# A change to a kernel

A Trainium2 kernel in raw Bass. Each change is traced through the code before it is run; then its result is given, and at the end why.

## The inputs

From the reference program:

~~~python
D_MODEL = 2048
BATCH = 1
SEQ = 256
DEPTH = 1
GRID_W = 64
CTX_LEN = 256
Q_BLOCK = 128
HEAD_DIM = 128
BRANCH_W = 512
N_BRANCHES = 4
MIX_W = N_BRANCHES * BRANCH_W
A_HEADS = 4
A_KV_HEADS = 2
B_HEADS = 4
NA_KH = 8
NA_KW = 16
C_HEADS = 4
C_KV_HEADS = 2
WINDOW = 128
D_HEADS = 4
MLA_KV_RANK = 512
MLA_NOPE = 128
MLA_ROPE = 64
MLA_V = 128
MLA_QK = MLA_NOPE + MLA_ROPE
ROPE_THETA = 10000.0
EPS = 1e-6
IN_SPLITS = (
    A_HEADS * HEAD_DIM, A_KV_HEADS * HEAD_DIM, A_KV_HEADS * HEAD_DIM, BRANCH_W,
    B_HEADS * HEAD_DIM, B_HEADS * HEAD_DIM, B_HEADS * HEAD_DIM, BRANCH_W,
    C_HEADS * HEAD_DIM, C_KV_HEADS * HEAD_DIM, C_KV_HEADS * HEAD_DIM, BRANCH_W,
    D_HEADS * MLA_QK, MLA_KV_RANK, MLA_ROPE, BRANCH_W,
)
IN_COLS = sum(IN_SPLITS)
PLE_DIM = 256
SSM_HEAD_DIM = 64
SSM_INNER = D_MODEL
SSM_HEADS = SSM_INNER // SSM_HEAD_DIM
SSM_GROUPS = 4
SSM_STATE = 128
SSM_CONV = 4
SSM_CHUNK = 128
SSM_HPG = SSM_HEADS // SSM_GROUPS
ATT_HEAD_DIM = 64
FFN_CONV = 3
def setup_inputs(seed=0):
    out = dict(first_inputs(seed))
    for name, value in second_inputs(seed + 1).items():
        if name != "x":
            out[name + "_2"] = value
    return out
def setup_inputs(seed=0):
    import zlib
    import numpy as np
    out = dict(_drawn_inputs(seed))
    spreads = {}
    factors = {'ctx': 3.539,
     'norm_g': 8.0,
     'b_ada': 8.0,
     'a_q_g': 8.0,
     'a_k_g': 8.0,
     'b_q_g': 8.0,
     'b_k_g': 8.0,
     'b_rpb': 8.0,
     'c_q_g': 8.0,
     'c_k_g': 8.0,
     'c_sink': 8.0,
     'd_q_g': 8.0,
     'd_k_g': 8.0,
     'd_kv_g': 8.0,
     'd_w_uk': 6.962,
     'attn_norm_g_2': 3.142,
     'conv_b_2': 28.072,
     'd_skip_2': 200.0,
     'ssm_norm_g_2': 37.776,
     'q_norm_g_2': 67.683,
     'k_norm_g_2': 8.0,
     'sinks_2': 200.0,
     'ffn_norm_g_2': 13.317,
     'ffn_conv_b_2': 13.267,
     'ple_norm_g_2': 200.0,
     'ple_post_g_2': 200.0}
    for name, (base, spread) in spreads.items():
        noise = np.random.default_rng([zlib.crc32(name.encode()), seed]).standard_normal(out[name].shape)
        drawn = base * np.exp(spread * noise) if base else spread * noise
        out[name] = __import__('jax').numpy.asarray(drawn.astype(out[name].dtype))
    for name, factor in factors.items():
        out[name] = (out[name] * factor).astype(out[name].dtype)
    return out
~~~

## The kernel

This version passes the check below. Parts that the changes do not touch are left out, as marked.

~~~python
from contextlib import ExitStack
import numpy as np
import concourse.bass as bass
from concourse import mybir
F32 = mybir.dt.float32
FR = mybir.dt.float32r
I32 = mybir.dt.int32
ALU = mybir.AluOpType
ACT = mybir.ActivationFunctionType
AX = mybir.AxisListType.X
P = 128
D = 2048
NT = 2
# ... lines 14 to 24 left out
JOBS1 = [(512, 512, 4, 0), (0, 512, 2, None), (1024, 512, 2, None),
# ... lines 26 to 28 left out
PCW = 2624
JOBS2 = ([(5152, 512, "T"), (5120, 32, "N")] + [(c, 512, "T") for c in range(5664, 8224, 512)]
         + [(c, 512, "F") for c in range(2048, 5120, 512)] + [(c, 512, "T") for c in range(0, 2048, 512)])
# ... lines 32 to 34 left out
def shape_constants():
# ... lines 36 to 46 left out
    for off, n in ((K_ROPEH, 64), (K_ROPER, 32)):
        f = n // 2
        inv = (np.float32(10000.0) ** (-np.arange(f, dtype=np.float32) / np.float32(f))).astype(np.float32)
        for t in range(NT):
# ... lines 51 to 53 left out
            c[:, off + 2 * n * t:off + 2 * n * t + n] = np.cos(ang)
            c[:, off + 2 * n * t + n:off + 2 * n * (t + 1)] = np.sin(ang)
# ... lines 56 to 77 left out
def build(nc, a, out):
    ctx = ExitStack()
    with ctx:
# ... lines 81 to 89 left out
        XH, XL = XHL[:, 0, :], XHL[:, 1, :]
        TMP = at("tmp", 51032, [P, 2, 512])
# ... lines 92 to 107 left out
        PX = at("px", 35840, [P, NT, IN1])
        PC = at("pc", 20480, [P, NT, PCW])
        RPB = [PX[0:64, h // 2, 2560 + 896 * (h % 2):3456 + 896 * (h % 2)].rearrange("p (r c) -> p r c", r=7)
               for h in range(4)]
        SQ = at("sq1", 49792, [P, 1024])
        RT = at("rope_tmp", 25728, [P, 4, 384])
# ... lines 114 to 124 left out
        RTAB = at("rope_tab", 51800, [P, 256])
# ... lines 126 to 134 left out
        Z = at("z", 12288, [P, NT, D])
# ... lines 136 to 173 left out
        PXH, PXL = at("p_hi", 49152, [P, 512], FR), at("p_lo", 49664, [P, 512], FR)
# ... lines 175 to 177 left out
        bank = [ctx.enter_context(nc.psum_tensor(f"bank{i}", [P, 512], F32)) for i in range(8)]
# ... lines 179 to 200 left out
        evac = sem("evac")
# ... lines 202 to 209 left out
        sc_done = sem("scores_done")
# ... lines 211 to 219 left out
        ht_copied = sem("heads_t_copied")
# ... lines 221 to 261 left out
        N_IN1, J_IN1 = 0, 8
        N_KV, J_KV = N_IN1 + 15 * 8, J_IN1 + 15
        N_O1, J_O1 = N_KV + 4, J_KV + 2
# ... lines 265 to 273 left out
        def banks_of(j):
            return bank[0:4] if j % 2 == 0 else bank[4:8]
# ... lines 276 to 283 left out
        def kv_banks(j):
            return banks_of(j + 1)
# ... lines 286 to 305 left out
        def tiles_of(phase):
            if phase == "in1":
                return [[(a["w_in"], 256 * g, 2, c, w) for g in range(8)] for c, w, _, _ in JOBS1]
            if phase == "kv":
                return [[(a[x], 256 * g, 2, 0, 512) for g in range(2)] for x in ("d_w_uk", "d_w_uv")]
            if phase == "o1":
                return [[(a["w_out"], 256 * g, 2, c, 512) for g in range(8)] for c in range(0, D, 512)]
            if phase == "in2":
                return [[(a["w_in_2"], 0, 16, c, w)] if w == 32 else
                        [(a["w_in_2"], 256 * g, 2, c, w) for g in range(8)] for c, w, _ in JOBS2]
            if phase == "o2":
                return [[(a["w_out_2"], 256 * g, 2, c, 512) for g in range(16)] for c in range(0, D, 512)]
            if phase == "dn":
                return [[(a["w_down_2"], 256 * g, 2, c, 512) for g in range(22)] for c in range(0, D, 512)]
            if phase == "pp":
                return [[(a["w_ple_proj_2"], 0, 2, c, 512)] for c in range(0, D, 512)]
            if phase == "pg":
# ... lines 323 to 327 left out
        for n, (jj, g) in enumerate(IN1_ORDER):
            TILES.append(floats(IN1_T[jj][g]))
            if g == 7:
                LAST[n] = J_IN1 + jj
        for first, jobs in ((N_KV, KV_T), (N_O1, O1_T),
# ... lines 333 to 335 left out
            for job in jobs:
                TILES.extend(floats(t) for t in job)
                LAST[len(TILES) - 1] = J_IN1 + len(LAST)
        assert N_END == len(TILES)
        QKV_JOBS = {1: "A", 4: "B", 8: "C"}
        GATE_JOBS = {2: "A", 6: "B", 9: "C"}
# ... lines 342 to 346 left out
        KVH = {"A": 2, "B": 4, "C": 2, "D": 4}
        COL = {"A": A0, "B": B0, "C": C0, "D": D0}
        PCC = {"A": 0, "B": 512, "C": 1536, "D": 2048}
        OCOL = {"A": 0, "B": 512, "C": 1024, "D": 1536}
        GCOL = {"A": 1024, "B": 3072, "C": 4608, "D": DG}
        SSQ = {"A": 48, "B": 96, "C": 136, "D": 72}
# ... lines 353 to 356 left out
        def kd(tt):
            return PX[:, tt % 2, 768 * (tt // 2):768 * (tt // 2) + 768].rearrange("p (h d) -> p h d", h=4)
        def vd(tt):
            return PX[:, tt, CKV:CKV + 512] if tt < 2 else PC[:, tt - 2, 2048:2560]
        def value1(m, h, blk):
# ... lines 362 to 364 left out
            if blk < 2:
                return PC[:, blk, PCC[m] + KVH[m] * P + j * P:PCC[m] + KVH[m] * P + (j + 1) * P]
            c = COL[m] + 512 + KVH[m] * P + j * P
            return PX[:, blk - 2, c:c + P]
        def key_rows(m, j, blk, lo, n):
            if m == "D":
                return kd((blk + 2) % 4)[:, j, lo:lo + n]
            if blk < 2:
                return PC[:, blk, PCC[m] + j * P + lo:PCC[m] + j * P + lo + n]
            c = COL[m] + 512 + j * P + lo
            return PX[:, blk - 2, c:c + n]
        def query_rows(m, h, t, lo, n):
            hd = 192 if m == "D" else P
            c = COL[m] + h * hd + lo
            return PX[:, t, c:c + n]
        QTS = {"A": QT, "B": QT, "C": QTR, "D": QTD}
# ... lines 381 to 385 left out
        def key_group(m, j, lo, n, dst):
            return [key_rows(m, j, blk, lo, n) for blk in range(4)], dst
# ... lines 388 to 430 left out
        ROUNDS = {
# ... lines 432 to 434 left out
            R_KV: [([PX[:, t, CKV + k * P:CKV + (k + 1) * P] for t in range(NT)]
                    + [PC[:, t, 2048 + k * P:2048 + (k + 1) * P] for t in range(NT)],
# ... lines 437 to 445 left out
        def _(sp):
            def load(n, dst, src, slot, first=False):
                if not first:
                    sp.wait_ge(lo_ready, n - (RING - 1))
                sp.dma_start(dst, src).then_inc(w_in[slot], 16)
# ... lines 451 to 474 left out
            for n in range(6, N_KV):
# ... lines 476 to 479 left out
            for first, jobs in ((N_KV, KV_T), (N_O1, O1_T), (N_IN2, IN2_T), (N_O2, O2_T), (N_PP, PP_T)):
# ... lines 481 to 502 left out
        def _(g):
# ... lines 504 to 509 left out
            def roots(col, n, size, ready=None):
# ... lines 511 to 516 left out
                own(nc.gpsimd.tensor_scalar(s, s, 1.0 / size, EPS, ALU.mult, ALU.add))
# ... lines 518 to 521 left out
            def roots_h():
# ... lines 523 to 525 left out
                own(nc.gpsimd.tensor_tensor(v[:, :, 0:2], v[:, :, 0:2], v[:, :, 2:4], ALU.add))
                s = ST[:, 40:42]
                own(nc.gpsimd.tensor_tensor(s.rearrange("p (t j) -> p t j", j=1), v[:, :, 0:1], v[:, :, 1:2], ALU.add))
                own(nc.gpsimd.tensor_scalar(s, s, 1.0 / D, EPS, ALU.mult, ALU.add))
# ... lines 530 to 539 left out
            own(nc.gpsimd.tensor_scalar(ST[:, 32:34], ST[:, 32:34], 1.0 / D, EPS, ALU.mult, ALU.add))
# ... lines 541 to 547 left out
            g.dma_start(RTAB[:, :], a["const"][:, K_ROPEH:K_ROPEH + 256]).then_inc(s_tabh, 16)
            own(nc.gpsimd.memset(PX[0:64, :, 2560:4352], 0.0))
# ... lines 550 to 552 left out
            g.dma_start(rpb_dram.rearrange("p (t c) -> p t c", t=NT), PX[0:64, :, 2560:4352]).then_inc(s_rpb, 16)
            roots(SSQ["A"], 16, P)
            roots(SSQ["B"], 24, P)
# ... lines 556 to 565 left out
            own(nc.gpsimd.tensor_scalar(dq, dq, 1.0 / 192, EPS, ALU.mult, ALU.add))
            nc.gpsimd.tensor_tensor(dq, dq, half[:, 0:8], ALU.pow).then_inc(s_dqr, 1)
            roots(36, 4, 512)
            g.wait_ge(tile_used, N_KV)
# ... lines 570 to 613 left out
        def _(act):
# ... lines 615 to 623 left out
            def copy(dst, src):
                return nc.scalar.activation(dst, src, ACT.Copy)
            def phase(first, end, copy_out, later=None, moving=None, begin=None):
                for n in range(begin or first + 2, end + 2):
                    if moving is not None and n - 2 - first < len(ROUNDS[moving]):
                        one_round(moving, n - 2 - first)
                    split(n)
                    if n - 2 in LAST:
                        act.wait_ge(tile_used, n - 1)
                        copy_out(LAST[n - 2])
                    for back in range(3, 14):
                        if later and n - back in LAST and n - back >= first:
                            later(LAST[n - back], back)
# ... lines 637 to 639 left out
            def one_round(first, k):
                r, (_, pieces, place) = first + k, ROUNDS[first][k]
                act.wait_ge(tr, r + 1)
                if pieces[0][3] is not None and r % 2 == 1:
                    if r >= 2:
                        act.wait_ge(xl_ready, r - 1)
                    for c0, c1, scale, shift in pieces:
                        ins = nc.scalar.activation(TMP[:, 1, c0:c1], round_bank(r)[:, c0:c1], ACT.Identity, scale=scale,
                                                   bias=shift)
                    own(ins)
                    copy(XH[:, place:place + 512], TMP[:, 1, :]).then_inc(xh_ready, 1)
                    return
                for c0, c1, scale, shift in pieces:
                    dst, src = (PXH if first == R_PP else XH)[:, place + c0:place + c1], round_bank(r)[:, c0:c1]
                    if scale is None:
                        ins = copy(dst, src)
                    elif shift is None:
                        ins = nc.scalar.activation(dst, src, ACT.Copy, scale=scale)
                    else:
                        ins = nc.scalar.activation(dst, src, ACT.Identity, scale=scale, bias=shift)
# ... lines 660 to 669 stand in the diff
                        if t == 0 or k < 3:
                            own(ins)
                    if k == 3:
                        ins.then_inc(sums, 1)
                return f
            def groups(first, todo, b0=6):
                for k, (src, dst) in enumerate(todo, first):
                    act.wait_ge(ht, k + 1)
                    n = dst.shape[0]
                    b = bank[b0 + k % 2][0:n, :]
                    if len(dst.shape) == 3:
                        b = b.rearrange("p (a c) -> p a c", a=dst.shape[1])
                    copy(dst, b).then_inc(ht_copied, 1)
            def prob(u, s_of, width, nh, sink, buf):
                act.wait_ge(nm_ready, u + 1)
                if u >= 2:
                    act.wait_ge(pt_done, u - 1)
                for i in range(nh):
                    ins = nc.scalar.activation(buf[:, u % 2, i * width:(i + 1) * width],
                                               score_bank(u)[:, i * width:(i + 1) * width], ACT.Exp,
# ... lines 690 to 739 left out
            split(8)
            def out_in1(j):
                c, w, nt, pc = JOBS1[j - J_IN1]
                if j == J_IN1:
                    act.wait_ge(s_modc, 4)
                if j == J_IN1 + 5:
                    act.wait_ge(s_rpb, 16)
                if j == J_IN1 + 10:
                    act.wait_ge(s_gcols, 1)
                for tt in range(nt):
                    dst = PX[:, tt, c:c + w] if tt < NT else PC[:, tt - NT, pc:pc + w]
                    ins = copy(dst, banks_of(j)[tt][:, 0:w])
                ins.then_inc(evac, 1)
            def gate_exp(m, k):
                act.wait_ge(sums, k)
                nc.scalar.activation(SQ[:, :].rearrange("p (t n) -> p t n", t=NT),
                                     PX[:, :, GCOL[m]:GCOL[m] + 512], ACT.Tanh, scale=0.5).then_inc(se_exp, 1)
            def later_in1(j, back):
                m = GATE_JOBS.get(j - J_IN1)
# ... lines 759 to 765 stand in the diff
            def attend1(first, end, begun=False):
                if not begun:
                    prob1(first)
                for u in range(first, end):
                    if u + 1 < end:
                        prob1(u + 1)
                    copy_pt(u, PT)
                    if 2 <= u <= 5:
                        one_round(R_KV, u - 2)
                    if u == 6:
                        gate_exp("D", 5)
                    for k in GROUPS_AT.get(u, ()):
                        groups(k, GROUPS1[k:k + 1])
            groups(0, GROUPS1[0:4])
            attend1(0, 8)
            def out_kv(j):
                if j == J_KV:
                    act.wait_ge(o_done, 8)
                    for tt in range(4):
                        ins = copy(kd(tt)[:, :, 0:P], kv_banks(j)[tt][:, :].rearrange("p (h d) -> p h d", h=4))
                else:
                    for tt in range(2, 4):
                        ins = copy(vd(tt), kv_banks(j)[tt][:, :])
                ins.then_inc(evac, 1)
            def later_kv(j, back):
                if j == J_KV and back == 3:
                    groups(4, GROUPS1[4:10], 2)
            phase(N_KV, N_O1 - 1, out_kv, later_kv)
# ... lines 794 to 796 left out
            out_kv(J_KV + 1)
# ... lines 798 to 807 left out
            phase(N_O1, N_IN2, gate_rows, later_o1, R_O1)
            job_squares(J_O1, JUNK)(J_O1 + 3, 3)
            def out_in2(j):
                c, w, kind = JOBS2[j - J_IN2]
                b = banks_of(j)
                if j == J_IN2:
                    act.wait_ge(rstd, 7)
                if kind == "N":
                    copy(DTF[0:32, :], b[0][0:32, 0:256]).then_inc(dt_rows, 1)
                    return
                if kind == "F":
# ... lines 819 to 822 left out
                for t in range(NT):
                    if c < 2048:
                        dst = Z[:, t, c:c + w]
                    elif c < 7200:
                        dst = Q2[:, t, c - 5152:c - 5152 + w]
                    else:
                        dst = KV2[:, t, c - 7200:c - 7200 + w]
                    ins = nc.scalar.activation(dst, b[t][:, 0:w], ACT.Copy, scale=ST[:, 40 + t:41 + t])
                ins.then_inc(evac, 1)
            def later_in2(j, back):
                c, w, kind = JOBS2[j - J_IN2]
                if w == 32 and back == 3:
                    act.wait_ge(dt_t, 1)
                    for t in range(NT):
                        ins = nc.scalar.activation(DTR[:, t, :], banks_of(j)[1][:, 32 * t:32 * t + 32], ACT.Copy,
# ... lines 838 to 843 left out
                    act.wait_ge(s_dt_v, 1)
                    own(nc.scalar.activation(DT_E, DT_T, ACT.Exp))
                    nc.scalar.activation(DT_EA, S2[:, 32:64], ACT.Exp)
                    nc.scalar.activation(DT_L, DT_E, ACT.Ln, bias=1.0).then_inc(s_dt_a, 1)
                if w == 32 and back == 6:
                    act.wait_ge(s_ang, 1)
                    nc.scalar.activation(SIN, ANG, ACT.Sin)
                    nc.scalar.activation(COS, ANG2, ACT.Sin).then_inc(s_sin, 1)
                if c < 2048 and back == 3:
                    act.wait_ge(evac, j + 1)
                    if c:
                        act.wait_ge(z_done, c // W)
                    nc.scalar.activation(ZE[:, :, :], Z[:, :, c:c + W], ACT.Tanh, scale=0.5).then_inc(se_exp, 1)
                if kind == "F" and back == 5:
                    q = (c - 2048) // W
                    act.wait_ge(xb_ready, q + 1)
                    if q >= 2:
                        act.wait_ge(cv_used, q - 1)
                    for i in range(4):
                        k = 4 * q + i
# ... lines 864 to 870 stand in the diff
            for n in range(N_IN2 + 2, N_IN2 + 5):
                split(n)
            one_round(R_IN2, 6)
            one_round(R_IN2, 7)
            def decay(b):
                act.wait_ge(seg_ps, b + 1)
                if b >= 3:
                    act.wait_ge(y_mm, b - 2)
                nc.scalar.activation(m_ring(b), bank[b % 4][:, :].rearrange("p (h l) -> p h l", h=4),
                                     ACT.Exp).then_inc(seg_e, 1)
            def states_step(i):
                if i == 5:
                    act.wait_ge(s_dt_v, 3)
                    nc.scalar.activation(DEC, DL, ACT.Exp)
                    nc.scalar.activation(E1, CS[:, 32:64], ACT.Exp).then_inc(s_dt_a, 1)
                if i == 6:
                    act.wait_ge(s_hs, 16)
                if 6 <= i < 15:
                    groups(HT_XS + i - 6, XS_GROUPS[i - 6:i - 5])
                if i in (22, 23):
# ... lines 891 to 896 left out
            phase(N_IN2, NZ, out_in2, later_in2, begin=N_IN2 + 5)
            for n in range(NZ + 2, N_O2 + 2):
                phase(N_IN2, n - 1, out_in2, later_in2, begin=n)
# ... lines 900 to 966 left out
            phase(N_O2, N_PP, lambda j: None, later_o2, R_O2)
# ... lines 968 to 978 left out
            GB, UB = banks_of(J_UP), banks_of(J_UP + 1)
# ... lines 980 to 1021 left out
            phase(N_DN + 2, N_PG, lambda j: None, later_dn, begin=N_DN + 9)
# ... lines 1023 to 1036 left out
            def out_pg(j):
                if j > J_PG:
                    act.wait_ge(evac, j)
                for t in range(NT):
                    ins = nc.scalar.activation(SG[:, t, :], banks_of(j)[t][:, :], ACT.Tanh, scale=ST[:, 42 + t:43 + t])
                ins.then_inc(se_exp, 1)
            phase(N_PG, N_END, out_pg, begin=N_PG + 7)
        @block.vector
        def _(dve):
            own = Chain(dve, v_own)
            tt_, ts_, stt = nc.vector.tensor_tensor, nc.vector.tensor_scalar, nc.vector.scalar_tensor_tensor
            def lo(n, slot, size):
                dve.wait_ge(hi_ready, n + 1)
                tt_(wlo[:, slot, 0:size], raw[:, slot, 0:size], whi[:, slot, 0:size].bitcast(F32),
                    ALU.subtract).then_inc(lo_ready, 1)
# ... lines 1052 to 1054 left out
            def phase(first, end, copy_out=None, later=None, moving=None, begin=None):
                for n in range(begin or first + 2, end + 2):
                    if moving is not None and (moving in (R_O1, R_O2)) <= n - 2 - first < len(ROUNDS[moving]):
                        one_round(moving, n - 2 - first)
                    split(n)
                    for gate_no in GATE_AT.get(n - 1, ()):
                        gate_tile(gate_no)
                    if n == N_IN1 + 77:
                        gate_columns()
                    if copy_out and n - 2 in LAST:
                        dve.wait_ge(tile_used, n - 1)
                        copy_out(LAST[n - 2])
                    for back in range(3, 14):
                        if later and n - back in LAST and n - back >= first:
                            later(LAST[n - back], back)
# ... lines 1070 to 1072 left out
            def one_round(first, k):
                r, (_, pieces, place) = first + k, ROUNDS[first][k]
                dve.wait_ge(xh_ready, r + 1)
                if pieces[0][3] is not None and r % 2 == 0:
                    if r >= 2:
                        dve.wait_ge(xl_ready, r - 1)
                    for c0, c1, scale, shift in pieces:
                        ins = ts_(TMP[:, r % 2, c0:c1], round_bank(r)[:, c0:c1], scale, shift, ALU.mult, ALU.add)
                    own(ins)
                if pieces[0][3] is not None:
                    tt_(XL[:, place:place + 512], TMP[:, r % 2, :], XH[:, place:place + 512].bitcast(F32),
                        ALU.subtract).then_inc(xl_ready, 1)
                    return
                xh, xl = (PXH, PXL) if first == R_PP else (XH, XL)
                for c0, c1, scale, _ in pieces:
                    lo_, hi_ = xl[:, place + c0:place + c1], xh[:, place + c0:place + c1].bitcast(F32)
                    src = round_bank(r)[:, c0:c1]
                    if scale is None:
                        ins = tt_(lo_, src, hi_, ALU.subtract)
                    else:
                        ins = stt(lo_, src, scale, hi_, ALU.mult, ALU.subtract)
                ins.then_inc(xl_ready, 1)
            def silu_from_tanh(t, x):
                own(stt(t, t, 1.0, x, ALU.add, ALU.mult))
                return ts_(x, t, 0.5, None, ALU.mult)
            def heads3(ap, nh):
                return ap.rearrange("p (h d) -> p h d", h=nh)
            def per_head(col, nh, hd):
                return ST[:, col:col + nh].rearrange("p (h d) -> p h d", d=1).to_broadcast([P, nh, hd])
            def over_heads(ap, nh):
                return ap.rearrange("p (h d) -> p h d", h=1).to_broadcast([P, nh, ap.shape[1]])
            def squares(src, col, scratch):
                nh, hd = src.shape[1], src.shape[2]
                q = heads3(scratch[:, 0:nh * hd], nh)
                own(tt_(q, src, src, ALU.mult))
                own(nc.vector.tensor_reduce(ST[:, col:col + nh], q, AX, ALU.add))
            def scale_heads(src, col, gains):
                h = 0
                for n, gain in gains:
                    for k in range(h, h + n):
# ... lines 1113 to 1129 stand in the diff
            nc.vector.tensor_copy(CT.rearrange("p (k w) -> p w k", w=2),
                                  bank[4][:, 0:32].rearrange("p (w k) -> p w k", w=2))
            dve.wait_ge(s_ones, 1)
            nc.vector.tensor_copy(CT32[:, :, 0:2].rearrange("p k w -> p w k"),
                                  bank[4][:, 0:32].rearrange("p (w k) -> p w k", w=2)).then_inc(s_ctc, 1)
            dve.wait_ge(s_xrs, 1)
            for t in range(NT):
                ts_(H0N[:, t, :], H0N[:, t, :], ST[:, 32 + t:33 + t], None, ALU.mult)
            dve.wait_ge(rstd, 1)
            for t in range(NT):
                ins = ts_(CX[:, t, :], CX[:, t, :], ST[:, 34 + t:35 + t], None, ALU.mult)
            ins.then_inc(xn_ready, 1)
            dve.wait_ge(s_colp, 1)
            nc.vector.tensor_copy(COLS[:, 0:124], bank[5][:, 0:124])
            ts_(COLS[:, 128:224], bank[5][:, 128:224], 0.5, None, ALU.mult)
            own(nc.vector.tensor_copy(COLS[:, 224:256], bank[5][:, 224:256]))
            own(ts_(COLS[:, 80:104], COLS[:, 80:104], 0.5, None, ALU.mult))
            dve.sem_inc(s_cols, 1)
            def mod_columns(i):
                dve.wait_ge(s_modc, i + 1)
# ... lines 1150 to 1153 left out
                own(tt_(sb, b[:, 0], pair(MCOL_B[:, 16 + 4 * i:20 + 4 * i]), ALU.add))
                tt_(bb, b[:, 1], pair(MCOL_B[:, 4 * i:4 * i + 4]), ALU.add)
                own(stt(sb, sb, 1.0, pair(COLS[:, 4 * i:4 * i + 4]), ALU.add, ALU.mult))
# ... lines 1157 to 1172 left out
            def gate_tile(g):
                c, k = g // 8, 2 * (g % 8)
                dve.wait_ge(gw_in[g % 2], 16 * (g // 2 + 1))
                for i in range(2):
# ... lines 1177 to 1179 left out
                    else:
                        ins = stt(GACC[c][:, :], w, s, GACC[c][:, :], ALU.mult, ALU.add)
                    own(ins)
                dve.sem_inc(gw_used, 1)
            def gate_columns():
                dve.wait_ge(s_gc, 1)
                own(tt_(GCOLS, bank[7][:, 0:32].rearrange("p (k w) -> p k w", w=2)[:, :, 0], GCOL_B, ALU.add))
                dve.sem_inc(s_gcols, 1)
            gains = {"A": (G1B[:, 0:128], G1B[:, 128:256]), "B": (G1B[:, 256:384], G1B[:, 384:512]),
                     "C": (G1B[:, 512:640], G1B[:, 640:768]), "D": (G1D[:, 0:192], G1D[:, 192:384])}
            def qk_parts(m):
                nk = KVH[m]
                if m == "D":
                    return ([(heads3(PX[:, t, D0:D0 + 768], 4), 4, SSQ[m] + 4 * t, t) for t in range(NT)]
                            + [(kd(tt), 0, SSQ[m] + 8 + 4 * tt, tt if tt < NT else None) for tt in range(4)])
                return ([(heads3(PX[:, t, COL[m]:COL[m] + 512 + nk * P], 4 + nk), 4, SSQ[m] + (4 + nk) * t, t)
                         for t in range(NT)]
                        + [(heads3(PC[:, t, PCC[m]:PCC[m] + nk * P], nk), 0, SSQ[m] + (4 + nk) * NT + nk * t, None)
                           for t in range(NT)])
            def head_squares(m, i):
                src, _, col, _ = qk_parts(m)[i]
                squares(src, col, SQ)
            def head_scale(m, i):
# ... lines 1203 to 1214 stand in the diff
            def negmax(u, nh, width, scale, masked, nsink):
                dve.wait_ge(sc_done, u + 1)
                if masked is not None:
                    cols, mask = masked
                    own(tt_(cols, cols, mask, ALU.add))
                own(nc.vector.tensor_reduce(MX[:, u % 4, 0:nh],
                                            score_bank(u)[:, :].rearrange("p (h k) -> p h k", h=nh), AX, ALU.max))
                if nsink is None:
                    ts_(NM[:, u % 4, 0:nh], MX[:, u % 4, 0:nh], -scale, None, ALU.mult).then_inc(nm_ready, 1)
                    return
                own(stt(NM[:, u % 4, 0:nh], MX[:, u % 4, 0:nh], -scale, nsink, ALU.mult, ALU.min))
                tt_(MX[:, u % 4, 0:nh], NM[:, u % 4, 0:nh], nsink, ALU.subtract).then_inc(nm_ready, 1)
            def denominator(u, nh, sink):
                dve.wait_ge(ex_done, u + 1)
                if sink:
                    own(tt_(SM[:, u % 4, 0:nh], SM[:, u % 4, 0:nh], ES[:, u % 4, 0:nh], ALU.add))
                own(nc.vector.reciprocal(RS[:, u % 4, 0:nh], SM[:, u % 4, 0:nh]))
                dve.wait_ge(pv_done, u + 1)
            def scores1(u):
                m, h, t = UNITS1[u]
                s = bank[u % 2]
                masked = None
                if m == "B":
# ... lines 1238 to 1242 left out
            def output1(u):
                m, h, t = UNITS1[u]
                denominator(u, 1, m == "C")
                stt(O1[:, t, OCOL[m] + h * P:OCOL[m] + (h + 1) * P], output_bank(u)[:, 0:P], RS[:, u % 4, 0:1],
                    PX[:, t, GCOL[m] + h * P:GCOL[m] + (h + 1) * P], ALU.mult, ALU.mult).then_inc(o_done, 1)
            def key_scale(h, tts):
                for tt in tts:
                    k = kd(tt)[:, h, :]
                    col = SSQ["D"] + 8 + 4 * tt + h
                    ins = stt(k, k, ST[:, col:col + 1], gains["D"][1], ALU.mult, ALU.mult)
                own(ins)
            def key_rope(pair, t):
                rope(kd(t)[:, 2 * pair:2 * pair + 2, P:192], RTABD[:, 64 * t:32 + 64 * t],
                     RTABD[:, 32 + 64 * t:64 + 64 * t], RT)
# ... lines 1257 to 1279 left out
                        dve.sem_inc(kd_ready, 1)
                if end == 32:
                    one_round(R_O1, 0)
                output1(end - 1)
            LATENT = [PX[:, tt, CKV:CKV + 512] if tt < 2 else PC[:, tt - 2, 2048:2560] for tt in range(4)]
            def later_in1(j, back):
                jj = j - J_IN1
                if jj in QKV_JOBS:
                    m = QKV_JOBS[jj]
                    if back == 3:
                        if m == "A":
                            dve.wait_ge(s_tabh, 7 * 16)
                        dve.wait_ge(evac, j + 1)
                    if back in (3, 4):
                        head_squares(m, back - 3)
                    if back == 5:
                        head_squares(m, 2)
                        head_squares(m, 3)
                        dve.sem_inc(sums, 1)
                    if back == 8:
# ... lines 1300 to 1307 stand in the diff
                        dve.sem_inc(hd_ready, 1)
                if jj == 11:
                    if back == 3:
                        dve.wait_ge(evac, j + 1)
                    if back in (5, 6):
                        head_squares("D", back - 5)
                    if back == 6:
                        dve.sem_inc(s_dq, 1)
                    if back == 9:
                        dve.wait_ge(s_dqr, 1)
                        dve.wait_ge(s_tab, 6 * 16)
                    if back in (9, 11):
                        head_scale("D", (back - 9) // 2)
                    if back in (10, 12):
                        head_rope("D", (back - 10) // 2)
                    if back == 12:
                        dve.sem_inc(hd_ready, 1)
                if jj in GATE_JOBS and back == 5:
                    gate(GATE_JOBS[jj], 2 + MIX.index(GATE_JOBS[jj]))
                if jj == 13:
                    if back == 3:
                        dve.wait_ge(evac, j + 1)
                    if back in (3, 4, 5, 6):
                        squares(heads3(LATENT[back - 3], 1), 36 + back - 3, SQ)
                    if back == 6:
                        dve.sem_inc(sums, 1)
                    if back == 9:
                        dve.wait_ge(rstd, 5)
# ... lines 1336 to 1342 stand in the diff
                src = PX[:, tt, DROPE:DROPE + 64] if tt < 2 else PC[:, tt - 2, 2560:2624]
                ins = nc.vector.tensor_copy(kd(tt)[:, :, P:192], over_heads(src, 4))
            own(ins)
            dve.wait_ge(s_bm, 16 * 16)
            for t in range(NT):
                v = BM[:, t].rearrange("p h r c -> p (h r) c")
                ins = stt(v, v, 1.0 / S128, over_heads(BMK[:, :], 16), ALU.mult, ALU.add)
            own(ins)
            own(ts_(SNK1[:, 4:8], SNK1[:, 0:4], -1.0, None, ALU.mult))
            def later_kv(j, back):
                if j == J_KV and back == 3:
                    dve.wait_ge(evac, J_KV + 1)
                    for tt in range(4):
                        head_squares("D", 2 + tt)
                    dve.sem_inc(sums, 1)
            def out_kv(j):
                if j == J_KV + 1:
                    for tt in range(2):
                        ins = nc.vector.tensor_copy(vd(tt), kv_banks(j)[tt][:, :])
                    ins.then_inc(s_uv, 1)
            phase(N_KV, N_O1 - 1, out_kv, later_kv)
# ... lines 1364 to 1367 left out
            out_kv(J_KV + 1)
            attend1(8, 32, True)
            def out_o1(j):
# ... lines 1371 to 1375 left out
                for t in range(NT):
                    ins = tt_(TMP[:, t, :], banks_of(j)[t][:, :], GATE[:, c:c + W], ALU.mult)
                own(ins)
                ins = tt_(H[:, :, c:c + W], H[:, :, c:c + W], TMP[:, :, :], ALU.add)
# ... lines 1380 to 1383 left out
            phase(N_O1, N_IN2, out_o1, later_o1, R_O1)
            def normalize(src, col, parts, dst):
                for k in parts:
                    c = k * W
                    for t in range(NT):
                        ins = ts_(dst[:, t, c:c + W], src[:, t, c:c + W], ST[:, col + t:col + t + 1], None, ALU.mult)
                    ins.then_inc(xn_ready, 1)
            def dt_part(back):
                if back == 3:
                    dve.wait_ge(s_t5, 9 * 16)
                    dve.wait_ge(evac, J_IN2 + 2)
                    own(tt_(DT_V, DTR, S2[:, 0:32].rearrange("p (a h) -> p a h", a=1).to_broadcast([P, NT, 32]),
                            ALU.add))
# ... lines 1397 to 1402 left out
                if back == 4:
# ... lines 1404 to 1406 left out
                    for part in (6.28125, 0.0019350051879882812, 3.019915981956753e-07):
                        own(stt(ANG, ANG_K, -part, ANG, ALU.mult, ALU.add))
                if back == 5:
# ... lines 1410 to 1412 left out
                    ts_(ANG2, ANG2, float(np.pi / 2), None, ALU.add).then_inc(s_ang, 1)
                if back == 7:
                    dve.wait_ge(s_dt_a, 1)
                    own(stt(DT, DT_V, 0.0, DT_L, ALU.max, ALU.add))
# ... lines 1417 to 1420 left out
            def qk_part(k, j, back):
# ... lines 1422 to 1428 left out
                if back == 4:
                    nc.vector.tensor_reduce(ST[:, QK2 + 16 * k:QK2 + 16 * k + 16], heads3(SQ2[:, :], 16), AX,
                                            ALU.add).then_inc(sums, 1)
# ... lines 1432 to 1440 left out
                if back == 8:
                    if k == 0:
                        dve.wait_ge(s_sin, 1)
                    for t in range(NT):
                        rope(heads[t][:, :, 0:16], COS_[:, t, :], SIN_[:, t, :], RT2)
                    if k == 4:
                        dve.sem_inc(qk_ready, 1)
            def later_in2(j, back):
                c, w, kind = JOBS2[j - J_IN2]
# ... lines 1450 to 1457 left out
                if kind != "F":
                    return
                q = (c - 2048) // W
                if back == 3:
                    dve.wait_ge(low_copied, q + 1)
                    for i in range(4):
                        x = xbc(4 * q + i)[:, 0, :]
                        ins = tt_(x, banks_of(j)[i][:, 0:256], x, ALU.add)
# ... lines 1466 to 1473 left out
                if back in (6, 7, 8):
# ... lines 1475 to 1477 left out
                    for i in range(4):
# ... lines 1479 to 1481 left out
                        ins = stt(y[:, tap:256], x[:, 0:256 - tap], wt, y[:, tap:256], ALU.mult, ALU.add)
# ... lines 1483 to 1486 left out
                if back == 11:
                    dve.wait_ge(cve_ready, q + 1)
                    own(stt(xbc(4 * q, 4), CVE[:, q % 2], 1.0, CV[:, q % 2], ALU.add, ALU.mult))
# ... lines 1490 to 1508 left out
            def states_step(i):
                if i == 3:
                    dve.wait_ge(s_cs, 1)
                    own(nc.vector.tensor_copy(CS, bank[2][:, 0:96]))
                    tt_(DL, CS[:, 64:96], CS[:, 0:32], ALU.subtract).then_inc(s_dt_v, 1)
# ... lines 1514 to 1535 left out
                if i in (25, 26, 28, 29):
# ... lines 1537 to 1542 left out
                    own(tt_(Y[:, 1, k * W:(k + 1) * W], Y[:, 1, k * W:(k + 1) * W], YO[:, :], ALU.add))
# ... lines 1544 to 1546 left out
            phase(N_IN2, NZ, None, later_in2, begin=N_IN2 + 5)
            for n in range(NZ + 2, N_O2 + 2):
                phase(N_IN2, n - 1, None, later_in2, begin=n)
                states_step(n - NZ)
            def add_y(k):
# ... lines 1552 to 1554 left out
                own(tt_(yv, bank[6 + k % 2][:, :], yv, ALU.add))
# ... lines 1556 to 1596 left out
            def add_h(first):
                def f(j):
                    c = (j - first) * W
                    for t in range(NT):
                        h = H[:, t, c:c + W]
                        ins = tt_(h, banks_of(j)[t][:, :], h, ALU.add)
# ... lines 1603 to 1608 left out
            phase(N_O2, N_PP, add_h(J_O2), later_o2, R_O2)
# ... lines 1610 to 1620 left out
            def whole(b4, count):
                dve.wait_ge(low_copied, count)
                for f in range(4):
                    ins = tt_(UX[:, f, :], b4[f][:, 0:256], UX[:, f, :], ALU.add)
                own(ins)
                dve.sem_inc(evac, 1)
            def conv3(acc, chunk, part):
                def tap(k, i):
                    x, y = UX[:, i, :], acc[:, i, :]
                    wt = FC[:, bass.ds(chunk + ((2 - k) * 88 + i), 1)]
                    if k == 0:
                        return ts_(y, x, wt, FC[:, bass.ds(chunk + (264 + i), 1)], ALU.mult, ALU.add)
                    return stt(y[:, k:256], x[:, 0:256 - k], wt, y[:, k:256], ALU.mult, ALU.add)
# ... lines 1634 to 1642 left out
            def after_up(pair, part):
# ... lines 1644 to 1647 left out
                if part == 4:
                    dve.wait_ge(e_ready, pair + 1)
                    own(stt(EG[:, :, :], EG[:, :, :], 1.0, AG[:, :, :], ALU.add, ALU.mult))
                if part == 5:
                    stt(EG[:, :, :], EG[:, :, :], 0.5, AU[:, :, :], ALU.mult, ALU.mult).then_inc(ff_ready, 1)
            def low_product(pair, place):
                dve.wait_ge(ff_hi, pair + 1)
                sl = bass.ds(place, 1024) if not isinstance(place, int) else slice(place, place + 1024)
                tt_(XL[:, sl].rearrange("p (c t) -> p c t", c=4), EG[:, :, :],
                    XH[:, sl].bitcast(F32).rearrange("p (c t) -> p c t", c=4), ALU.subtract).then_inc(ff_lo, 1)
# ... lines 1658 to 1665 left out
            GB, UB = banks_of(J_UP), banks_of(J_UP + 1)
# ... lines 1667 to 1696 left out
            phase(N_DN + 2, N_PG, add_h(J_DN), later_dn, begin=N_DN + 9)
# ... lines 1698 to 1701 left out
            def out_pg(j):
# ... lines 1703 to 1711 left out
                own(stt(SG[:, :, :], SG[:, :, :], 1.0, PE_[:, :, c:c + W], ALU.add, ALU.mult))
                stt(H[:, :, c:c + W], SG[:, :, :], 0.5, H[:, :, c:c + W], ALU.mult, ALU.add).then_inc(evac, 1)
            phase(N_PG, N_END, out_pg, begin=N_PG + 5)
        @block.tensor
        def _(pe):
# ... lines 1717 to 1720 left out
            def token_major(b4, nt, t, k0, last, stride, base, width, slot, xh=XH, xl=XL, c0=0):
                for c in range(c0, t):
# ... lines 1723 to 1725 left out
                    for tt in range(nt):
                        o = base + k * stride + tt * P
                        for i, (x, w) in enumerate(((xl, wh), (xh, wh), (xh, wl))):
                            ins = mm(b4[tt][:, 0:width], x[:, o:o + P], w, start=k == 0 and i == 0,
# ... lines 1730 to 1762 left out
            def jobs(first, j0, tiles, stride, base=0, kinds=None, nts=None, moving=None, normalized=None):
                n = first
                for jj, job in enumerate(tiles):
# ... lines 1766 to 1770 left out
                    for t in job:
# ... lines 1772 to 1796 left out
                        if kinds and kinds[jj] == "N":
                            tile(n, n % RING, lambda: narrow(banks_of(j)[0], n % RING, base))
                        elif kinds and kinds[jj] == "F":
                            tile(n, n % RING, lambda: feature_major(banks_of(j), t[2], k0, last, n % RING, base))
                        else:
                            tile(n, n % RING, lambda: token_major(banks_of(j), nts[jj] if nts else NT, t[2], k0, last,
# ... lines 1803 to 1824 left out
                        if n == N_IN2 + 8:
                            pe.wait_ge(rstd, 7)
                            for tt in range(NT):
                                ins = mm(bank[2][:, tt * P:(tt + 1) * P], ST[:, 40 + tt:41 + tt].to_broadcast([P, P]),
                                         ID[:, :], start=True, stop=True)
                            ins.then_inc(rb_ps, 1)
                        if n == N_IN2 + 10:
                            pe.wait_ge(dt_rows, 1)
                            for tt in range(NT):
                                ins = nc.tensor.transpose(banks_of(J_IN2 + 1)[1][:, 32 * tt:32 * tt + 32],
                                                          DTF[0:32, tt * P:(tt + 1) * P], ID[0:32, 0:32])
# ... lines 1836 to 1882 left out
            def in1_tile(n):
                jj, g = IN1_ORDER[n]
                pe.wait_ge(xl_ready, R_X + 2 * g + 2)
                tile(n, n % RING, lambda: token_major(banks_of(J_IN1 + jj), JOBS1[jj][2], 2, 2 * g, KD - 1, 512, 0, 512,
# ... lines 1887 to 1920 left out
            pe.wait_ge(evac, J_IN1)
# ... lines 1922 to 1924 left out
            jobs(16, J_IN1 + 2, IN1_T[2:], 512, 0, nts=[j[2] for j in JOBS1[2:]])
# ... lines 1926 to 1947 left out
            def attend1(first, end, begun=False):
# ... lines 1949 to 1956 left out
                    if u + 2 < end:
                        scores1(u + 2)
                    if u == 9:
                        pe.wait_ge(s_uv, 1)
                        pe.wait_ge(evac, J_O1)
                    if u > first:
                        values1(u - 1)
                    if 4 <= u <= 5:
                        one_round(R_KV, u - 2)
                    if u == 31:
                        for k in range(3):
                            one_round(R_O1, k)
                    for k in GROUPS_AT.get(u, ()):
                        if k == 10:
                            pe.wait_ge(hd_ready, 3)
                        if k == 14:
                            pe.wait_ge(hd_ready, 4)
                        if k in (16, 22):
                            pe.wait_ge(kd_ready, k // 11)
                        groups(k, GROUPS1[k:k + 1])
                values1(end - 1)
            pe.wait_ge(hd_ready, 1)
            groups(0, GROUPS1[0:4])
            attend1(0, 8)
            pe.wait_ge(xl_ready, R_O1)
            for n in range(N_KV, N_O1):
                j, g = J_KV + (n - N_KV) // 2, (n - N_KV) % 2
                if n == N_KV + 2:
                    pe.wait_ge(o_done, 8)
                if n == N_KV + 3:
                    pe.wait_ge(hd_ready, 2)
                    pe.wait_ge(evac, J_KV + 1)
                    groups(4, GROUPS1[4:10], 2)
                if n < N_KV + 3:
                    tile(n, n % RING, lambda: token_major(kv_banks(j), 4, 2, 2 * g, 3, 512, 0, 512, n % RING))
                    continue
                pe.wait_ge(lo_ready, n + 1)
                token_major(kv_banks(j), 4, 1, 2 * g, 3, 512, 0, 512, n % RING)
                scores1(8)
                scores1(9)
                token_major(kv_banks(j), 4, 2, 2 * g, 3, 512, 0, 512, n % RING, c0=1).then_inc(tile_used, 1)
            attend1(8, 32, True)
            pe.wait_ge(o_done, 31)
            jobs(N_O1, J_O1, O1_T, 256, moving=R_O1)
            TRI, SLT, ONE = KC2[:, 256:384], KC2[:, 384:512], KC2[:, 512:640]
            def seg(b):
# ... lines 2003 to 2145 left out
            def up_job(j, n, counted):
                pe.wait_ge(evac, counted(j - 1, 2))
                for g in range(8):
# ... lines 2149 to 2155 left out
                    tile(counted(n + g, 16), (n + g) % RING,
                         lambda: feature_major(banks_of(j), 2, 2 * g, KD - 1, (n + g) % RING))
# ... lines 2158 to 2165 left out
def kernel(**inputs):
# ... lines 2167 to 2174 left out
    for name, value in {**inputs, "const": shape_constants()}.items():
# ... lines 2176 to 2182 left out
        aps[name] = nc.dram_tensor(f"in_{name}", v.shape, mybir.dt.from_np(v.dtype), kind="ExternalInput").ap()
    out = nc.dram_tensor("out", (1, NT * P, D), F32, kind="ExternalOutput").ap()
# ... lines 2185 to 2187 left out
~~~

## The check

Each version is built for the chip and then run in the instruction-level simulator with its race detector on. The run must end, and the outputs must be finite and agree with the reference within bounds. A version can fail by a data race, a semaphore race, a deadlock, NaN or inf, wrong values, a read of memory that it has not written, or a refusal by the build. The simulator fills memory that was never written with NaN and refuses most reads of bytes that still belong to an earlier tile. The race detector takes semaphore waits and drains, with what follows from them, as order. Queue order serves between TensorE's matmuls and transposes, except in the row-tile case below; on another engine it does not order a compute instruction's write after an earlier compute instruction's read, whatever the distance. It also counts as data races, when nothing orders them, two engines on one PSUM bank and 32-partition quadrant, reads included; two matmuls from different row tiles of one tiling mode into one bank and quadrant; and two Pool instructions in which different Q7 cores both read or both write the same 16 partitions, the cores being counted from each operand's start partition. A wait on an engine's compute instruction covers its earlier compute instructions. Most reads of SBUF or PSUM bytes last written under another tensor's name are refused, padding included.

## Change 1, to the kernel above

~~~diff
--- before.py
+++ after.py
@@ -660,10 +660,10 @@
                 ins.then_inc(xh_ready, 1)
             def job_squares(first, junk):
                 def f(j, back):
-                    if back != 3:
+                    k = j - first
+                    if back != (4 if k < 3 else 3):
                         return
                     act.wait_ge(evac, j + 1)
-                    k = j - first
                     for t in range(NT):
                         ins = nc.scalar.activation(junk[:, 0:W], H[:, t, k * W:(k + 1) * W], ACT.Square,
                                                    accum_out=ST[:, 112 + 4 * t + k:113 + 4 * t + k])
@@ -759,7 +759,7 @@
                 if m and back == 3:
                     act.wait_ge(evac, j + 1)
                     gate_exp(m, 2 + MIX.index(m))
-            phase(N_IN1, N_KV, out_in1, later_in1, begin=9)
+            phase(N_IN1, N_KV, lambda j: j < J_KV - 1 and out_in1(j), later_in1, begin=9)
             def prob1(u):
                 m, _, _ = UNITS1[u]
                 prob(u, S192 if m == "D" else S128, 512, 1, m == "C", PR)
@@ -864,7 +864,7 @@
                         ins = nc.scalar.activation(CV[:, q % 2, i:i + 1, :], xbc(k), ACT.Identity,
                                                    scale=COLS[:, 200 + k:201 + k], bias=COLS[:, 80 + k:81 + k])
                     ins.then_inc(tap0, 1)
-                if kind == "F" and back == 10:
+                if kind == "F" and back == 9:
                     q = (c - 2048) // W
                     act.wait_ge(cv_ready, q + 1)
                     nc.scalar.activation(CVE[:, q % 2], CV[:, q % 2], ACT.Tanh).then_inc(cve_ready, 1)
@@ -1113,17 +1113,19 @@
                         ins = stt(src[:, k, :], src[:, k, :], ST[:, col + k:col + k + 1], gain, ALU.mult, ALU.mult)
                     h += n
                 own(ins)
-            def rope(src, cos, sin, tmp):
+            def rope(src, cos, sin, tmp, halves=(0, 1)):
                 nh, n = src.shape[1], src.shape[2] // 2
                 x1, x2 = src[:, :, 0:n], src[:, :, n:2 * n]
                 c, s = over_heads(cos, nh), over_heads(sin, nh)
                 v = [heads3(tmp[:, k, 0:nh * n], nh) for k in range(4)]
-                tt_(v[0], x1, c, ALU.mult)
-                tt_(v[1], x2, s, ALU.mult)
-                tt_(v[2], x1, s, ALU.mult)
-                own(tt_(v[3], x2, c, ALU.mult))
-                tt_(x1, v[0], v[1], ALU.subtract)
-                own(tt_(x2, v[2], v[3], ALU.add))
+                if 0 in halves:
+                    tt_(v[0], x1, c, ALU.mult)
+                    tt_(v[1], x2, s, ALU.mult)
+                    tt_(v[2], x1, s, ALU.mult)
+                    own(tt_(v[3], x2, c, ALU.mult))
+                if 1 in halves:
+                    tt_(x1, v[0], v[1], ALU.subtract)
+                    own(tt_(x2, v[2], v[3], ALU.add))
             dve.wait_ge(se_exp, 1)
             silu_from_tanh(CE[0:32, :], CROW[0:32, :]).then_inc(s_silc, 1)
             dve.wait_ge(s_ct, 1)
@@ -1203,12 +1205,12 @@
                 src, nq, col, _ = qk_parts(m)[i]
                 nk = src.shape[1] - nq
                 scale_heads(src, col, ([(nq, gains[m][0])] if nq else []) + ([(nk, gains[m][1])] if nk else []))
-            def head_rope(m, i):
+            def head_rope(m, i, halves=(0, 1)):
                 src, _, _, t = qk_parts(m)[i]
                 if m == "D":
                     rope(src[:, :, P:192], RTABD[:, 64 * t:32 + 64 * t], RTABD[:, 32 + 64 * t:64 + 64 * t], RT)
                 else:
-                    rope(src, RTAB[:, 128 * t:128 * t + 64], RTAB[:, 128 * t + 64:128 * t + 128], RT)
+                    rope(src, RTAB[:, 128 * t:128 * t + 64], RTAB[:, 128 * t + 64:128 * t + 128], RT, halves)
             def gate(m, k):
                 dve.wait_ge(se_exp, k)
                 own(silu_from_tanh(SQ[:, :].rearrange("p (t n) -> p t n", t=NT), PX[:, :, GCOL[m]:GCOL[m] + 512]))
@@ -1300,8 +1302,8 @@
                         dve.wait_ge(rstd, 2 + MIX.index(m))
                     if back in (8, 10):
                         head_scale(m, (back - 8) // 2)
-                    if back in (9, 11) and m != "B":
-                        head_rope(m, (back - 9) // 2)
+                    if 9 <= back <= 12 and m != "B":
+                        head_rope(m, (back - 9) // 2, ((back - 9) % 2,))
                     if back == 12:
                         head_scale(m, 2)
                         head_scale(m, 3)
@@ -1336,7 +1338,15 @@
                         for tt in range(4):
                             ins = ts_(LATENT[tt], LATENT[tt], ST[:, 36 + tt:37 + tt], None, ALU.mult)
                         ins.then_inc(xn_ready, 1)
-            phase(N_IN1, N_KV, None, later_in1, begin=9)
+            def out_in1(j):
+                if j == J_KV - 1:
+                    c, w, nt, pc = JOBS1[j - J_IN1]
+                    dve.wait_ge(evac, j)
+                    for tt in range(nt):
+                        dst = PX[:, tt, c:c + w] if tt < NT else PC[:, tt - NT, pc:pc + w]
+                        ins = nc.vector.tensor_copy(dst, banks_of(j)[tt][:, 0:w])
+                    ins.then_inc(evac, 1)
+            phase(N_IN1, N_KV, out_in1, later_in1, begin=9)
             attend1(0, 8)
             dve.wait_ge(o_done, 8)
             for tt in range(4):
~~~

### Trace

1. The diff, hunk by hunk.
 - ACT `job_squares`: for k<3 the squares move from back 3 to back 4; k=3 stays. Touches `H`, junk, `ST[:,112..]`, `evac`, `sums`.
 - ACT in1 phase: the copy-out of job J_KV-1 is skipped.
 - ACT in2: the `CVE` Tanh moves from back 10 to back 9. Touches `CV`, `CVE`, `cv_ready`, `cve_ready`.
 - DVE `rope`: split into `halves`, products into tmp and then the combination.
 - `head_rope`: passes `halves` on, except for D.
 - `later_in1`: rope runs at backs 9, 10, 11, 12, one half each.
 - DVE in1 phase: gains `out_in1`, which copies the last job's banks to PX/PC and increments `evac`.

2. `job_squares`. Are all four k still computed, and before `sums`? For o1 each job has 8 tiles. k=0 ends at tile N_O1+7, so back 4 is n=N_O1+11. k=2 ends at N_O1+23, so n=N_O1+27, well inside a range ending at N_IN2+1. k=3 ends at N_O1+31 and is run by the explicit `job_squares(J_O1, JUNK)(J_O1 + 3, 3)`, which takes the back 3 arm. That is later in ACT's program, so `sums` still follows all four. With 16 tiles (o2) or 22 (dn), k=2 is even farther ahead.

3. Could the H chunk change within the extra tile? DVE writes chunk c only in job c, and ACT still waits `evac, j+1`. The next write of that chunk is a phase later, behind the normalisation that needs `sums`. How `later_o1` forwards `back` is left out; the function filters `back` itself, so it is shaped to receive every value.

4. `CVE` at back 9. Can ACT wait for something DVE does only afterwards? DVE's taps run at backs 6, 7, 8; the `cv_ready` line is left out, close after them. In its iteration n, ACT does `split(n)` before `later`, so `hi_ready` for n is already given and DVE can reach its own iteration n, back 9 included. DVE's use is at back 11 behind `cve_ready, q + 1`. No cycle on the printed lines.

5. Slot reuse of `CVE[:, q % 2]`: the previous reader is q-2 at back 11. F jobs have 8 tiles, so q's back 9 is q-2's back 25. The `cv_ready` increment for q comes from DVE after that read, so the wait orders it.

6. `rope` halves. For A, job 1 ends near tile 15: back 8 scales i=0; back 9 makes v[0..3] for i=0; back 10 scales i=1 and then combines i=0; back 11 makes products for i=1; back 12 combines i=1, scales 2 and 3, then `hd_ready`. (10-9)//2=0 with half 1, (12-9)//2=1 with half 1: the indices are right.

7. Does anything overwrite `RT` between back 9 and 10? `head_scale(m, 1)` touches the t=1 rows of PX only. `gate` uses SQ at 49792. RT spans 25728 to 27264, and PC ends at 20480+2*2624=25728, so there is no overlap. D's rope is at job 11, about 24 tiles after C's at job 8. The last product is `own`ed, and that wait covers the three before it, so the later reads are ordered. In the combination both writes precede `hd_ready`, the second one owned.

8. The new DVE `out_in1`. J_IN1=8 and J_KV=23, so the job is j=22, in `bank[0:4]`. `dve.wait_ge(tile_used, n - 1)` at n=N_KV+1 gives `tile_used`≥N_KV, so PE has finished tile N_KV-1. `dve.wait_ge(evac, j)` asks 22, which ACT reaches after job 13; DVE then makes it 23.

9. Is that a semaphore race? ACT's next increment is in `out_kv(J_KV)`, behind `act.wait_ge(o_done, 8)`. `o_done` is incremented by DVE's `output1`, later in DVE's program than the copy. So 22 (ACT), 23 (DVE), 24 (ACT) have a fixed order.

10. The phase now also makes DVE wait `tile_used, n - 1` at every in1 job end. Deadlock? PE needs `lo` up to n-2, and DVE has already done `split(n)`, `gate_tile` and `gate_columns` for that n. ACT already waits the same count at the same n. DVE's `later` at n feeds `sums`, `hd_ready` and `xn_ready`; the printed PE waits on `hd_ready` come after the in1 jobs. No cycle appears.

11. PX write-after-read: PX's columns 2560:4352 were a table staging area and ACT waited `s_rpb` at job 5 and `s_gcols` at job 10. DVE never waits `s_rpb` in the printed code. `evac`≥22 is an ACT increment after both waits, so what they cover is ordered. The destination ends within PX; PX runs to SQ's 49792.

12. Readers that relied on ACT's own order: `gate_exp("D", 5)` at u=6 reads PX gate columns. `sums`≥5 comes from job 13, back 6, before the DVE copy, so that wait alone is not enough. But ACT has by then run `prob1(7)`, which waits `nm_ready, 8`; those increments come from DVE's `negmax`, after the copy in DVE's program. That orders the read.

13. Bank 0: `scores1` on DVE names `bank[u % 2]`, so PE's first score matmul writes bank 0, where DVE may still be reading job 22. The Trainium skill states that a TensorE write and a VectorE read in one bank and quadrant collide. Formerly `ht_copied` from ACT followed ACT's copy and would have been enough. Does PE wait on `evac` itself? Its lines there are left out. One inference helps: `groups(0, …)` writes banks 6 and 7, which job 13 (j=21, banks 4 to 7, four token tiles by the LATENT list) filled; `hd_ready, 1` is too early to free them, so some left-out wait must precede the groups, and a full `evac` count J_KV would be natural. The printed lines do not show the number.

14. Operand legality: `tensor_copy` from PSUM to fp32 SBUF on VectorE is allowed; width and tile count come from the same JOBS1 entry as before.

15. Weighing: ropes, squares and the Tanh are closed by program order and waits. The riskiest access is DVE's late read of banks 0 onward against the first scores; it rests on a left-out PE wait that the groups on banks 6 and 7 make likely. The riskiest printed one, ACT's D gate read, is closed by `act.wait_ge(nm_ready, u + 1)`. The forecast is a pass, with a bank 0 data race as the chief alternative.

Verdict before the run: it passes the check (chance of passing: 72 in 100).

### Result

The version failed with a data race.

~~~text
PsumBankConflict: PSUM bank conflict (core 0): PE WRITE(bank0) and the earlier DVE READ(bank0) both use PSUM bank 0, partitions 0-31, and nothing orders them: the earlier instruction is DVE instruction #390 and engine PE is only synchronized with DVE instructions through #383.
Prior Instruction I-5148 : DVE TensorCopy wait:S[evac]>=22 out=[dt.float32@px_83_set+6464:[[13952, 128], [1, 512]]] in=[dt.float32@bank0_set:[[512, 128], [1, 512]]] 
Current Instruction I-10414 :  PE Matmult wait:S[heads_t_copied]>=4 out=[dt.float32@bank0_set:[[512, 128], [1, 512]]] in=[dt.float32@kt1_96_set:[[2048, 128], [1, 512]], dt.float32@qt1_94_set:[[1024, 128], [1, 128]]] start_tensor_calc=True stop_tensor_calc=True tile_size=(128, 128) tile_position=(0, 0)  update:S[scores_done]++1
~~~

## Trying a fix

Step 13 found it: DVE #390, the `TensorCopy` waiting `evac` ≥ 22, may still be reading `bank0` when PE's first score `Matmult`, waiting only `heads_t_copied` ≥ 4, writes it; PE knows DVE through #383. PE must wait for the increment to J_KV before its first `attend1`.

~~~diff
--- before.py
+++ after.py
@@ -1988,4 +1988,5 @@
             pe.wait_ge(hd_ready, 1)
             groups(0, GROUPS1[0:4])
+            pe.wait_ge(evac, J_KV)
             attend1(0, 8)
             pe.wait_ge(xl_ready, R_O1)
~~~

`evac` reaches J_KV = 23 only on the last DVE copy, so the wait covers every copy out of job 22's banks. The copy needs `tile_used` N_KV and ACT's 22, both reached before this wait, so no cycle appears. ACT's next increment follows `o_done` ≥ 8, hence this wait, so no semaphore race. A pass is likely; the chief risk is a second fault in left-out lines, such as how `later_o1` forwards `back` or what uses `RT`. Chance of passing: 85 in 100.

The patched version passed the check.

The run confirms that the patched version passes; it was not run on a chip. The patch cures the fault: the count J_KV is reached only when DVE has copied out all of job 22's banks. `groups(0, GROUPS1[0:4])` stays ahead of the new wait, and no hunk of change 1 is given up. How `later_o1` forwards `back` stays unprinted; the pass does not prove each hunk alone.

## Why change 1 failed

The deciding rule is the checker's: two engines on one PSUM bank and quadrant need an order. The Trainium skill agrees: overlapping on a chip raises `PSUM_COLLISION`, and the reader mostly gets wrong data. A matmul landing first would also overwrite job 22's result. Before the change, ACT's program put its copy ahead of `copy(dst, b).then_inc(ht_copied, 1)`, so PE's wait on `ht_copied` covered it.

The trace in hindsight. Step 13 reached the right pair and even noted that `ht_copied` had covered ACT's copy. It then discounted the fault by supposing an unseen wait, for which "a full `evac` count J_KV would be natural".

Its own counting refutes that. Banks 6 and 7 were filled by j = 21, whose copy-out brings `evac` to 22. A wait that frees them therefore needs 22, while job 22's copy by DVE brings 23. Freeing the group banks gives no ground for expecting a wait on `J_KV`. Nor must a left-out wait precede the groups: for job 13 DVE's printed `dve.wait_ge(evac, j + 1)` already asks 22 at back 3, before DVE makes the low parts of the last in1 tiles, which PE uses before its groups.

The printed diff also adds no wait to PE, although the old order came through ACT alone, and the printed `pe.wait_ge(hd_ready, 1)` is too early, as the step itself implies. That made the race the better forecast.

Step 15 ranked it only as "the chief alternative". The value 22 in step 8, the increment order in step 9 and the ACT read in step 12 hold; the message confirms the wait value, and the patched version passed with the other two untouched.

To carry over. When a PSUM copy-out moves from one engine to another, list each later access to those banks by another engine, reads included, and check that some chain of waits still orders it after the new reader: a semaphore raised by the old engine covered its copy only through that engine's program order.
